# A change to a kernel

A Trainium2 kernel in Tile for eight cores. Each change is traced through the code before it is run; then its result is given, and at the end why.

## The inputs

From the reference program:

~~~python
D_MODEL = 1024
BATCH = 1
SEQ = 512
DEPTH = 1
D_MIX = D_MODEL
D_HG = D_MIX // 2
HG_HEAD_DIM = 128
HG_HEADS = D_HG // HG_HEAD_DIM
D_RG = D_MIX - D_HG
RG_BLOCKS = 8
RG_BLOCK_DIM = D_RG // RG_BLOCKS
RG_CONV_W = 4
RG_CONV_LEFT = RG_CONV_W // 2
RG_C = 8.0
D_FF = 2816
CHUNK = 64
EPS = 1e-6
N_MOD = 9
IN_COLS = 5 * D_HG + 2 * D_RG
kernel_name = "hymba_hgrn2_rglru_macaron_adaln"
~~~

The reference program's inputs, by name, type and shape, before any split over the cores:

~~~text
x: bfloat16 [1, 512, 1024]
c: bfloat16 [1, 1024]
w_ada: bfloat16 [1, 1024, 9216]
b_ada: bfloat16 [1, 9216]
ffn1_norm: bfloat16 [1, 1024]
ffn1_w1: bfloat16 [1, 1024, 2816]
ffn1_w3: bfloat16 [1, 1024, 2816]
ffn1_w2: bfloat16 [1, 2816, 1024]
mix_norm: bfloat16 [1, 1024]
w_in: bfloat16 [1, 1024, 3584]
hg_lb_fwd: bfloat16 [2, 512]
hg_lb_bwd: bfloat16 [2, 512]
hg_out_norm: bfloat16 [1, 128]
rg_conv_w: bfloat16 [1, 4, 512]
rg_conv_b: bfloat16 [1, 512]
rg_wa_fwd: bfloat16 [1, 8, 64, 64]
rg_ba_fwd: bfloat16 [1, 512]
rg_wx_fwd: bfloat16 [1, 8, 64, 64]
rg_bx_fwd: bfloat16 [1, 512]
rg_lam_fwd: bfloat16 [1, 512]
rg_wa_bwd: bfloat16 [1, 8, 64, 64]
rg_ba_bwd: bfloat16 [1, 512]
rg_wx_bwd: bfloat16 [1, 8, 64, 64]
rg_bx_bwd: bfloat16 [1, 512]
rg_lam_bwd: bfloat16 [1, 512]
w_out: bfloat16 [1, 1024, 1024]
ffn2_norm: bfloat16 [1, 1024]
ffn2_w1: bfloat16 [1, 1024, 2816]
ffn2_w3: bfloat16 [1, 1024, 2816]
ffn2_w2: bfloat16 [1, 2816, 1024]
final_norm: bfloat16 [1024]
~~~

## The kernel

This version passes the check below. Parts that the changes do not touch are left out, as marked.

~~~python
import numpy as np
import ml_dtypes
from concourse import mybir
import concourse.bass as bass
F32 = mybir.dt.float32
BF = mybir.dt.bfloat16
U8 = mybir.dt.uint8
AF = mybir.ActivationFunctionType
OP = mybir.AluOpType
ET = mybir.EngineType
G8 = [list(range(8))]
EPS = 1e-6
W8 = ("core_a", "core_b", "hbm")
NPBF = ml_dtypes.bfloat16
LV = 7
LNEXP = "natural_log_exp_and_others"
EXPTH = "exp_and_others"
SILUSET = "silu_and_others"
def input_shard_spec():
    s = {
        "x": (None, W8, None), "c": (None, W8), "w_ada": (None, W8, None),
        "ffn1_w1": (None, None, W8), "ffn1_w3": (None, None, W8), "ffn1_w2": (None, W8, None),
# ... lines 23 to 32 left out
def _tables():
    i = np.arange(128)
    u, t = i[:, None], i[None, :]
    X = u ^ t
# ... lines 37 to 63 left out
def _static():
    i = np.arange(128)
    ident = (i[:, None] == i[None, :]).astype(np.float32)
    dup = ((i[:, None] % 64) == (i[None, :] % 64)).astype(np.float32)
    return np.concatenate([ident, dup, np.ones((128, 128), np.float32)], 1).astype(NPBF)
def kernel(tc, ins, outs):
    with tc.manual_schedule(engines={ET.Activation, ET.PE, ET.DVE, ET.SP, ET.Pool}):
        _body(tc, ins, outs)
def _body(tc, ins, outs):
    nc = tc.nc
    V, S, P, T, Q = nc.vector, nc.scalar, nc.gpsimd, nc.tensor, nc.sync
# ... lines 75 to 87 left out
    ):
        ring = [0]
        def psum(name="p", dt=F32, shape=(128, 512), pool=None):
            if pool is None:
                pool = (psp, pse, pss_, psp, pse, pss_, psp)[ring[0] % 7]
                ring[0] += 1
            return pool.tile(list(shape), dt, name=name, tag="p")
        def warm(n, rhs, pool=None):
            d = psum("pw", pool=pool) if pool else ps1.tile([128, 512], F32, name="po")
            for _ in range(n):
                T.matmul(d[:], lhsT=rhs[:, 0:128], rhs=rhs, start=True, stop=True)
        kp = lambda ap: ap.rearrange("(k p) c -> p k c", p=128)
        rows = lambda ap: ap.rearrange("(j p) -> j p", p=128)
        zer = sb.tile([128, 512], BF, name="zer")
        st1 = sb.tile([32, 128], BF, name="st1")
        st2 = sb.tile([128, 128], BF, name="st2")
# ... lines 104 to 106 left out
        stat = sb.tile([128, 384], BF, name="stat")
        ident, dup, ones = stat[:, 0:128], stat[:, 128:256], stat[:, 256:384]
        xo = sb.tile([64, 1024], BF, name="xo")
        stc = sb.tile([1, 128], BF, name="stc")
        S.dma_start(out=stat[:], in_=stat_d[:, :])
        Q.dma_start(out=xo[:], in_=ins["x"][0])
        wadaA = sb.tile([128, 2048], BF, name="wadaA", tag="wg")
        Q.dma_start(out=wadaA[:], in_=ins["w_ada"][0, :, 0:2048])
        w1, w3, w2 = [None, None], [None, None], [None, None]
        def load_ffn(n, gate=None):
            f = "ffn%d_" % (n + 1)
            w1[n] = sb.tile([128, 8, 352], BF, name=f + "w1", tag="w1")
            w3[n] = sb.tile([128, 8, 352], BF, name=f + "w3", tag="w3")
            w2[n] = sb.tile([128, 3, 1024], BF, name=f + "w2", tag="w2")
            if gate is not None:
                for w in (w1[n], w3[n], w2[n]):
                    V.tensor_copy(w[0:1, 0, 0:1], gate)
            r1, r3 = kp(ins[f + "w1"][0]), kp(ins[f + "w3"][0])
            for k in (slice(0, 2), slice(2, 4), slice(4, 8)) if n == 0 else (slice(0, 4), slice(4, 8)):
                if n == 0 and k.start == 4:
                    yield
                Q.dma_start(out=w1[n][:, k, :], in_=r1[:, k, :])
                Q.dma_start(out=w3[n][:, k, :], in_=r3[:, k, :])
            if n == 0:
                yield
            Q.dma_start(out=w2[n][:, 0:2, :], in_=kp(ins[f + "w2"][0, 0:256]))
            Q.dma_start(out=w2[n][0:96, 2, :], in_=ins[f + "w2"][0, 256:352])
        loads1 = load_ffn(0)
        next(loads1)
        pid = Q.partition_id()
        head = pid // 2
        dr = pid % 2
        mhalf = sb.tile([128, 1], F32, name="mhalf")
        epst = sb.tile([128, 2], F32, name="epst")
        P.memset(mhalf[:], -0.5)
        P.memset(epst[:, 0:1], EPS)
        P.memset(epst[:, 1:2], 1e-18)
        P.dma_start(out=stc[:], in_=ins["c"][0:1, :])
        P.dma_start(out=st1[16:24, :], in_=rows(ins["ffn1_norm"][0]))
        P.dma_start(out=st1[0:16, :], in_=rows(ins["b_ada"][0, 0:2048]))
        P.dma_start(out=st2[8:16, :], in_=rows(ins["mix_norm"][0]))
        P.dma_start(out=st2[16:24, :], in_=rows(ins["ffn2_norm"][0]))
        Q.dma_start(out=st2[64:120, :], in_=rows(ins["b_ada"][0, 2048:9216]))
        Q.dma_start(out=st2[33:35, :], in_=ins["hg_lb_fwd"][:, bass.ds(head * 128, 128)])
        Q.dma_start(out=st2[35:37, :], in_=ins["hg_lb_bwd"][:, bass.ds(head * 128, 128)])
        for a in (0, 64):
            Q.dma_start(out=st2[40:44, a:a + 64], in_=ins["rg_conv_w"][0])
            Q.dma_start(out=st2[44:45, a:a + 64], in_=ins["rg_conv_b"][0:1, :])
        def mods_mm(w, a, b, name, recv=True):
            n = b - a
            pm = psum("pm" + name)
            for j in range(n):
                T.matmul(pm[:, j:j + 1], lhsT=w[:, (a + j) * 128:(a + j + 1) * 128], rhs=cs[:], start=True, stop=True)
            mine = sb.tile([128, n], F32, name="mm" + name)
            V.tensor_copy(mine[:], pm[:, 0:n])
            return mine, sb.tile([128, 8, n], F32, name="me" + name) if recv else None
        def mods_sum(m, ev, bias):
            V.tensor_reduce(m, ev[:].rearrange("p r j -> p j r"), mybir.AxisListType.X, OP.add)
            V.tensor_tensor(m, m, bias, OP.add)
        ssq = sb.tile([64, 2], F32, name="ssq")
        mse = sb.tile([64, 1], F32, name="mse")
        rst = sb.tile([64, 1], F32, name="rst")
        dg = sb.tile([64, 64], BF, name="dg")
        xT = sb.tile([128, 8, 8, 64], BF, name="xT", tag="fe")
        xnT = sb.tile([128, 8, 64], BF, name="xnT")
        evA_ = sb.tile([128, 8, 16], F32, name="meA")
        with tc.collective(replica_groups=G8, shared_outs=[evA_[:], xT[:]], sems=5, stream="m") as cc:
            S.preload_act_table_set(SILUSET)
            warm(8, zer[:])
            scr = wk.tile([64, 1024], BF, name="scr", tag="za")
            S.activation(scr[:, 0:512], xo[:, 0:512], AF.Square, accum_out=ssq[:, 0:1])
            V.scalar_tensor_tensor(scr[:, 512:1024], xo[:, 512:1024], 1.0, xo[:, 512:1024], OP.mult, OP.mult, accum_out=ssq[:, 1:2])
            V.scalar_tensor_tensor(mse[:], ssq[:, 0:1], 1024.0 * EPS, ssq[:, 1:2], OP.add, OP.add)
            P.tensor_tensor(rst[:], mse[:], mhalf[0:64, 0:1], OP.pow)
            P.dma_start(out=st2[24:32, :], in_=rows(ins["final_norm"]))
# ... lines 182 to 184 left out
            cs = sb.tile([128, 1], BF, name="cs")
# ... lines 186 to 193 left out
            v1 = sb.tile([128, 24], F32, name="v1")
# ... lines 195 to 199 left out
            for i in range(4):
                d = xT[:, 2 * i:2 * i + 2]
                w_.append((cc.remote_dma_broadcast_einops(d, xnT[:, 2 * i:2 * i + 2, :], remote_sem=cc.sems[i],
                                                          repeat="R p d t -> S p d R t"), d))
            for s_, (inc, d) in zip([cc.sems[4]] + list(cc.sems[0:4]), w_):
                cc.wait_inc(s_, inc, acquire=[d])
        V.tensor_copy(v1[:], p1[:, 0:24])
        V.tensor_copy(w1[0][0:1, 4, 0:1], mineA[0:1, 0:1])
        V.tensor_copy(w3[0][0:1, 4, 0:1], mineA[0:1, 0:1])
        warm(6, zer[:])
        ga1 = sb.tile([128, 8], F32, name="ga1")
        evA = sb.tile([128, 16], F32, name="evA")
        mods_sum(evA[:], evA_, v1[:, 0:16])
        V.scalar_tensor_tensor(ga1[:], evA[:, 8:16], 1.0, v1[:, 16:24], OP.add, OP.mult)
        wa = sb.tile([128, 128], BF, name="wa")
        wx = sb.tile([128, 128], BF, name="wx")
        rxp = sb.tile([128, 516], BF, name="rxp")
        Vv = sb.tile([128, 4, 128], BF, name="Vv")
        V0 = sb.tile([128, 4, 128], BF, name="V0")
        V1 = sb.tile([128, 4, 128], BF, name="V1")
        f3 = sb.tile([128, 3, 512], BF, name="f3")
        Sin = sb.tile([128, 4, 128], BF, name="Sin")
# ... lines 222 to 224 left out
        next(loads1)
        wadaB = sb.tile([128, 7168], BF, name="wadaB", tag="wbig")
        Q.dma_start(out=wadaB[:, 0:3072], in_=ins["w_ada"][0, :, 2048:5120])
        for _ in loads1:
            pass
        for i, d in enumerate(("fwd", "bwd")):
            for j, nm in enumerate(("ba", "bx", "lam")):
                Q.dma_start(out=st2[37 + j:38 + j, 64 * i:64 * i + 64], in_=ins["rg_%s_%s" % (nm, d)][0:1, :])
        Q.dma_start(out=wadaB[:, 3072:7168], in_=ins["w_ada"][0, :, 5120:9216])
        win = sb.tile([128, 8, 512], BF, name="win")
        winr = kp(ins["w_in"][0])
        Q.dma_start(out=win[:, :, 128:256], in_=winr[:, :, bass.ds(dr * 512 + head * 128 + 512, 128)])
        Q.dma_start(out=win[:, :, bass.ds(dr * 64 + 384, 64)], in_=winr[:, :, bass.ds(pid * 64 + 3072, 64)])
        Q.dma_start(out=win[:, :, bass.ds(448 - dr * 64, 64)], in_=winr[:, :, bass.ds(pid * 64 + 2560, 64)])
        Q.dma_start(out=win[:, :, 0:128], in_=winr[:, :, bass.ds(head * 128, 128)])
        tabs = sb.tile([128, ntab], BF, name="tabs")
        Q.dma_start(out=tabs[:], in_=tabs_d.rearrange("d p c -> p d c")[:, bass.ds(dr, 1), :].rearrange("p d c -> p (d c)"))
        msk = sb.tile([128, 8, 64], U8, name="msk")
        Q.dma_start(out=msk[:].rearrange("p l t -> p (l t)"), in_=mask_d.rearrange("d p c -> p d c")[:, bass.ds(dr, 1), :].rearrange("p d c -> p (d c)"))
        for tl, nm in ((wa, "wa"), (wx, "wx")):
            Q.dma_start(out=tl[0:64, 0:64], in_=ins["rg_%s_fwd" % nm][0, 0])
            Q.dma_start(out=tl[64:128, 64:128], in_=ins["rg_%s_bwd" % nm][0, 0])
        Q.dma_start(out=win[:, :, 256:384], in_=winr[:, :, bass.ds(head * 128 + 1536, 128)])
        h1 = sb.tile([128, 8, 512], BF, name="h1", tag="hev")
# ... lines 249 to 256 left out
        MT = [(0, 128), (128, 128), (256, 96)]
        PC = [(0, 2), (2, 4), (4, 6), (6, 7), (7, 8)]
        def ffn_up(n, rhs, ksplit, mid=None, late=None, after=None):
            hid = sb.tile([128, 3, 512], BF, name="hid%d" % n, tag="hid")
            acc = [(psum("pa"), psum("pb")) for _ in MT]
            def mm(mi, which, k):
                m0, mw = MT[mi]
                w = (w1, w3)[which][n]
                T.matmul(acc[mi][which][0:mw, :], lhsT=w[:, k, m0:m0 + mw], rhs=rhs(k), start=(k == 0), stop=(k == 7))
# ... lines 266 to 271 left out
            for mi, (m0, mw) in enumerate(MT):
# ... lines 273 to 276 left out
                sl = wk.tile([128, 512], BF, name="sl")
# ... lines 278 to 280 left out
                else:
                    rsb, bias = late
                    za = wk.tile([128, 512], F32, name="za", tag="za")
                    V.tensor_tensor(za[0:mw], pa[0:mw, :], rsb[0:mw], OP.mult)
                    S.activation(sl[0:mw], za[0:mw], AF.Silu, bias=bias[0:mw, mi:mi + 1])
                    zb = wk.tile([128, 512], BF, name="zb")
# ... lines 287 to 291 left out
        def residual(xold, sums, gate, ga, name, send, lag=2, filler=None, defer=None):
            xnew = sb.tile([128, 8, 64], F32, name="x" + name, tag="xres" + name[-1])
            xg = sb.tile([128, 8, 64], BF, name="xg" + name, tag="xg")
            sq = wk.tile([128, 8, 64], BF, name="sq")
            rr = sb.tile([128, 1, 64], BF, name="rr" + name)
            pss = ps1.tile([128, 64], F32, name="po")
            def ss(a, b):
                for d in range(a, b):
                    T.matmul(pss[:], lhsT=ones, rhs=sq[:, d, :], start=(d == 0), stop=(d == 7))
# ... lines 301 to 314 left out
            def end():
# ... lines 316 to 319 left out
                ms = wk.tile([128, 64], F32, name="ms")
# ... lines 321 to 323 left out
                if filler:
                    sg_ = sb.tile([1, 1, 64], BF, name="sg_")
# ... lines 326 to 333 left out
        class Gather:
            def __init__(self, name, pieces, tag):
                self.ev = sb.tile([128, 8, 8, 64], BF, name="hev" + name, tag=tag)
                self.er = sb.tile([128, 1, 8, 64], BF, name="her" + name)
                self.eg = sb.tile([1, 1, 8, 64], BF, name="heg" + name)
                self.pieces, self.incs = pieces, []
                self.outs = [self.ev[:], self.er[:], self.eg[:]]
                self.n = len(pieces) + 2
            def start(self, cc, sems):
                self.cc, self.sems = cc, sems
            def send(self, t, a, b):
                dst = self.er[:] if a is None else self.eg[:] if a == "rms" else self.ev[:, a:b]
                src = t[:] if b is None else t[:, a:b, :]
                inc = self.cc.remote_dma_broadcast_einops(dst, src, remote_sem=self.sems[len(self.incs)],
                                                          repeat="R p d t -> S p d R t")
                self.incs.append((inc, dst))
            @property
            def hv(self):
                return self.ev[:].rearrange("p d r t -> p d (r t)")
            def finish(self, part=slice(None)):
                for s_, (inc, dst) in list(zip(self.sems, self.incs))[part]:
                    self.cc.wait_inc(s_, inc, acquire=[dst])
                f = lambda ap: ap.rearrange("p d r t -> p d (r t)")
                return f(self.ev[:]), f(self.er[:])
        def ffn_out(n, hid, xold, gate, ga, name, before, filler, gat):
            before()
            rcv = [sb.tile([128, 8, b - a, 64], BF, name="yrcv%d" % a, tag="yrcv%d" % a) for a, b in PC]
            snd = [sb.tile([128, b - a, 512], BF, name="ysnd%d" % a, tag="ysnd%d" % a) for a, b in PC]
            evc = filler[4]
            with tc.collective(replica_groups=G8, shared_outs=[r[:] for r in rcv] + gat.outs + [evc[:]], sems=len(PC) + gat.n + 1, stream="y") as cc:
                incs = []
                pys = {}
                gat.start(cc, cc.sems[len(PC):])
                def mm(dt, k):
                    if dt not in pys:
                        pys[dt] = psum("py")
                    mw = MT[k][1]
                    T.matmul(pys[dt][:], lhsT=w2[n][0:mw, k, dt * 128:(dt + 1) * 128], rhs=hid[0:mw, k, :],
                             start=(k == 0), stop=(k == 2))
                for dt in range(3):
                    mm(dt, 0)
                    mm(dt, 1)
                for q, (a, b) in enumerate(PC):
                    for dt in range(a, b):
                        for k in range(2 if dt < 3 else 0, 3):
                            mm(dt, k)
                        py, to, sc_ = pys[dt], snd[q][:, dt - a, :], gate[:, dt:dt + 1]
                        if dt in (2, 4, 6, 7):
                            S.activation(to, py[:], AF.Copy, scale=sc_)
                        else:
                            V.tensor_scalar(to, py[:], sc_, None, OP.mult)
                    incs.append(cc.remote_dma_broadcast_einops(rcv[q][:], snd[q][:], remote_sem=cc.sems[q],
                                                               rearrange="R p d (S t) -> S p R d t"))
                for q in range(len(PC)):
                    cc.wait_inc(cc.sems[q], incs[q], acquire=[rcv[q][:]])
                mine, ev = filler[3](), evc
                inc = cc.remote_dma_broadcast_einops(ev[:], mine[:], remote_sem=cc.sems[len(PC) + gat.n], repeat="R p f -> S p R f")
                cc.wait_inc(cc.sems[len(PC) + gat.n], inc, acquire=[ev[:]])
                def sums():
                    for q, (a, b) in enumerate(PC):
                        pr = psum("pr", F32, (128, (b - a) * 64), pool=pss_)
                        if q >= 2:
                            filler[0](q - 2)
                        for r in range(8):
                            T.matmul(pr[:], lhsT=ident, rhs=rcv[q][:, r].rearrange("p d t -> p (d t)"), start=(r == 0), stop=(r == 7))
                        yield a, b, pr
                xnew, xg, rr = residual(xold, sums(), None, ga, name, gat.send, filler=filler)
                return (xnew, xg, rr) + gat.finish(slice(1, None))
        def ffn_final(n, hid, xold, gate, ga):
            snd = [sb.tile([128, 8, 4, 32], BF, name="zsnd%d" % i, tag="ysnd%d" % (2 * i) if i < 3 else "zsnd3") for i in range(4)]
            rcv = [sb.tile([128, 8, 4, 32], BF, name="zrcv%d" % i, tag="yrcv%d" % (2 * i) if i < 3 else "zrcv3") for i in range(4)]
            fin = [sb.tile([128, 256], BF, name="fin%d" % s_) for s_ in range(2)]
            fe2 = sb.tile([128, 2, 8, 256], BF, name="fe2", tag="fe")
            fe = [fe2[:, s_] for s_ in range(2)]
            fr = [sb.tile([128, 8, 1], F32, name="fr%d" % s_) for s_ in range(2)]
            rs = [sb.tile([128, 1], F32, name="rsf%d" % s_) for s_ in range(2)]
            xn = sb.tile([128, 4, 4, 32], F32, name="xn", tag="xn")
            xf = [sb.tile([128, 2, 32, 4], BF, name="xf%d" % s_) for s_ in range(2)]
            sq = [sb.tile([128, 2, 4, 32, 4], BF, name="sqf%d" % s_) for s_ in range(2)]
# ... lines 413 to 415 left out
            with tc.collective(replica_groups=G8, shared_outs=[t[:] for t in rcv + fr] + fe, sems=10, stream="y") as cc:
                sems, incs = list(cc.sems), []
                pys = {}
                def mm(s_, dt, k):
                    if (s_, dt) not in pys:
                        pys[s_, dt] = psum("py", F32, (128, 256))
                    mw = MT[k][1]
                    T.matmul(pys[s_, dt][:], lhsT=w2[n][0:mw, k, dt * 128:(dt + 1) * 128], rhs=hv_[k][0:mw, s_],
                             start=(k == 0), stop=(k == 2))
                def bcast(dst, src, pat, **kw):
                    i = len(incs)
                    incs.append((cc.remote_dma_broadcast_einops(dst, src, remote_sem=sems[i], **{pat[0]: pat[1]}), dst))
# ... lines 428 to 442 left out
                for i in range(4):
                    cc.wait_inc(sems[i], incs[i][0], acquire=[rcv[i][:]])
                def total(i):
                    s_, c = i // 2, i % 2
                    pr = psum("pr", F32, (128, 128), pool=pss_)
                    for r in range(8):
                        T.matmul(pr[:], lhsT=ident, rhs=rcv[i][:, r].rearrange("p q t -> p (q t)"), start=(r == 0), stop=(r == 7))
                    x_ = xn[:, i]
                    V.tensor_tensor(x_, pr[:].rearrange("p (q t) -> p q t", t=32), xo_[:, c, s_], OP.add)
                    V.tensor_tensor(xf[s_][:, c].rearrange("p t q -> p q t"), x_, gao[:, c].unsqueeze(2).broadcast_to([128, 4, 32]), OP.mult)
                    S.activation(sq[s_][:, c], x_.unsqueeze(3).broadcast_to([128, 4, 32, 4]), AF.Square)
                def spread(i):
                    s_, cs_ = i // 2, slice(i % 2 * 128, i % 2 * 128 + 128)
                    pt = psum("pfin", BF, (128, 128), pool=psp)
                    T.transpose(pt[:], xf[s_][:, i % 2].rearrange("p t q -> p (t q)"), ident)
                    V.tensor_copy(fin[s_][:, cs_], pt[:])
                    bcast(fe[s_][:, :, cs_], fin[s_][:, cs_], ("repeat", "R p f -> S p R f"))
                def norm(s_):
                    ps_ = psum("pq_", F32, (128, 1), pool=pse)
                    for c in range(2):
                        for q in range(4):
                            T.matmul(ps_[:], lhsT=sq[s_][:, c, q].rearrange("p t e -> p (t e)"), rhs=ones[:, 0:1],
                                     start=(c == 0 and q == 0), stop=(c == 1 and q == 3))
                    ms = wk.tile([128, 1], F32, name="ms1")
                    S.activation(ms[:], ps_[:], AF.Ln, scale=1.0 / 1024, bias=epst[:, 0:1])
                    S.activation(rs[s_][:], ms[:], AF.Exp, scale=-0.5)
                    bcast(fr[s_][:], rs[s_][:], ("repeat", "R p f -> S p R f"))
                ov = out[0].rearrange("(r s t) (q f) -> s (t q) r f", s=2, t=32, q=4)
                def store(s_):
                    for i in range(4 + 3 * s_, 7 + 3 * s_):
                        cc.wait_inc(sems[i], incs[i][0], acquire=[incs[i][1]])
                    for r0, r1 in ((0, 2), (2, 8)):
                        for r in range(r0, r1):
                            if r < 5:
                                V.tensor_scalar(fe[s_][:, r, :], fe[s_][:, r, :], fr[s_][:, r, :], None, OP.mult)
                            else:
                                S.activation(fe[s_][:, r, :], fe[s_][:, r, :], AF.Copy, scale=fr[s_][:, r, :])
                        Q.dma_start(out=ov[s_][:, r0:r1, :], in_=fe[s_][:, r0:r1, :])
# ... lines 481 to 492 left out
        v2 = sb.tile([128, 120], F32, name="v2")
        xcur = sb.tile([128, 8, 64], F32, name="x0T", tag="xres0")
        hb = sb.tile([128, 2], F32, name="hb")
        gnh = sb.tile([128, 1], F32, name="gnh")
        lbd = sb.tile([128, 2], F32, name="lbd")
        cdiag = sb.tile([128, 4, 128], BF, name="cdiag")
        tb = lambda i, n=1: tabs[:, i * 128:(i + n) * 128]
        def mid():
            pxo = psum("pxo", BF, (128, 512))
            for k in range(8):
                T.transpose(pxo[:, k * 64:(k + 1) * 64], xo[:, k * 128:(k + 1) * 128], ident[0:64, 0:64])
            V.tensor_copy(xcur[:].rearrange("p d t -> p (d t)"), pxo[:])
            p2 = psum("pst2", BF, (128, 128))
            T.transpose(p2[:], st2[:], ident)
            V.tensor_copy(v2[:], p2[:, 0:120])
            V.tensor_scalar(hb[:], v2[:, 37:39], 0.5, None, OP.mult)
            V.tensor_scalar(gnh[:], v2[:, 32:33], 0.5, None, OP.mult)
            V.tensor_tensor(lbd[:], v2[:, 33:36:2], v2[:, 34:37:2], OP.subtract)
        mb1 = []
        def mid0():
            mine, ev = mods_mm(wadaB, 0, 24, "b")
            with tc.collective(replica_groups=G8, shared_outs=[ev[:]], sems=1, stream="mb") as cc:
                inc = cc.remote_dma_broadcast_einops(ev[:], mine[:], remote_sem=cc.sems[0], repeat="R p f -> S p R f")
                cc.wait_inc(cc.sems[0], inc, acquire=[ev[:]])
            mb1.append(ev)
        hid = ffn_up(0, lambda k: h1[:, k, :], 4, (mid0, mid))
        nlam = sb.tile([128, 1], F32, name="nlam")
        S.activation(nlam[:], v2[:, 39:40], AF.Softplus, scale=-1.0)
        S.preload_act_table_set(LNEXP)
        lbe_ = sb.tile([128, 2], F32, name="lbe_")
        S.activation(lbe_[:], lbd[:], AF.Exp)
        lbs = sb.tile([128, 2], F32, name="lbs")
        lb = sb.tile([128, 1], F32, name="lb")
        c2 = sb.tile([128, 2], F32, name="c2")
        nc4 = sb.tile([128, 1], F32, name="nc4")
        hsn = sb.tile([128, 2], F32, name="hsn")
        gm = sb.tile([128, 4, 8], F32, name="gm")
        rxm = sb.tile([128, 1], F32, name="rxm")
        cwm = sb.tile([128, 4], F32, name="cwm")
        evB = sb.tile([128, 56], F32, name="evB")
        def before_sums():
            mods_sum(evB[:, 0:24], mb1[0], v2[:, 64:88])
            V.tensor_scalar(gm[:, 3, :], evB[:, 0:8], 0.5, None, OP.mult)
            V.scalar_tensor_tensor(gm[:, 0, :], evB[:, 16:24], 1.0, v2[:, 8:16], OP.add, OP.mult)
            V.tensor_copy(sh23[:, 0, :], evB[:, 8:16])
        def params():
            V.tensor_scalar(lbe_[:], lbe_[:], 1.0, None, OP.add)
            V.reciprocal(lbs[:], lbe_[:])
            V.tensor_copy(lb[:], lbs[:, bass.ds(vdr, 1)])
            V.tensor_scalar(c2[:, 0:1], lb[:], -0.5, 0.5, OP.mult, OP.add)
            V.tensor_scalar(c2[:, 1:2], lb[:], -0.25, 0.25, OP.mult, OP.add)
            V.tensor_scalar(nc4[:], lb[:], 0.25, -0.25, OP.mult, OP.add)
            V.tensor_copy(rxm[:], tabs[:, 1408:1409])
            V.tensor_scalar(cwm[:], v2[:, 40:44], rxm[:], None, OP.mult)
            for j in range(4):
                V.tensor_scalar(cdiag[:, j, :], dup, cwm[:, j:j + 1], None, OP.mult)
        mb2 = [sb.tile([128, 8, 32], F32, name="mec")]
        def extra():
            return mods_mm(wadaB, 24, 56, "c", False)[0]
        def params2():
            mods_sum(evB[:, 24:56], mb2[0], v2[:, 88:120])
            V.tensor_scalar(hsn[:, 0:1], nlam[:, 0:1], -4.0, None, OP.mult)
            V.tensor_scalar(hsn[:, 1:2], nlam[:, 0:1], 4.0, None, OP.mult)
            V.scalar_tensor_tensor(gm[:, 1, :], evB[:, 40:48], 1.0, v2[:, 16:24], OP.add, OP.mult)
            V.tensor_scalar(gm[:, 2, :], evB[:, 48:56], 0.5, None, OP.mult)
            V.tensor_copy(sh23[:, 1, :], evB[:, 32:40])
        sh23 = sb.tile([128, 2, 8], BF, name="sh23")
        brow = sb.tile([1, 128], BF, name="brow")
        fb = sb.tile([128, 3], F32, name="fb")
        pfb = [None]
        PJ = [("pf", 128), ("prg", 384), ("pq", 0)]
        def shift_mm(i):
            if pfb[0] is None:
                pfb[0] = psum("pfb", F32, (128, 3), pool=pse)
            c0 = PJ[i][1]
            for k in range(8):
                T.matmul(pfb[0][:, i:i + 1], lhsT=win[:, k, c0:c0 + 128], rhs=sh23[:, 0, k:k + 1], start=(k == 0), stop=(k == 7))
        pjs = {}
        def pj(i, k):
            nm, c0 = PJ[i]
            if i not in pjs:
                pjs[i] = psum(nm, pool=psp)
            T.matmul(pjs[i][:], lhsT=win[:, k, c0:c0 + 128], rhs=g2.hv[:, k, :], start=(k == 0), stop=(k == 7))
        def early():
            g2.finish(slice(0, 1))
            for i in range(3):
                pj(i, 0)
        def late_ops():
            V.tensor_scalar(fb[:, 0:1], pfb[0][:, 0:1], 0.5, None, OP.mult)
            V.tensor_copy(fb[:, 1:3], pfb[0][:, 1:3])
            params()
            params2()
        g2 = Gather("2", PC, "hev")
        xcur, xg, rr, hv, er = ffn_out(0, hid, xcur, gm[:, 3, :], gm[:, 0, :], "1", before_sums, (shift_mm, early, late_ops, extra, mb2[0]), g2)
        RS = er[:, 0, :]
        SG = g2.eg[:].rearrange("p d r t -> p (d r t)")
        S.preload_act_table_set(EXPTH)
        ho = sb.tile([128, 8, 64], BF, name="ho")
        P.tensor_tensor(ho[:], xg[:], rr[:, 0:1, :].broadcast_to([128, 8, 64]), OP.mult)
        P.tensor_tensor(ho[:], ho[:], sh23[:, 0, :].unsqueeze(2).broadcast_to([128, 8, 64]), OP.add)
        wout = sb.tile([128, 8, 1024], BF, name="wout", tag="wbig")
        def proj(c0, name):
            pp = psum(name)
            for k in range(8):
                T.matmul(pp[:], lhsT=win[:, k, c0:c0 + 128], rhs=hv[:, k, :], start=(k == 0), stop=(k == 7))
            return pp
        flat = lambda t: t[:].rearrange("p c v -> p (c v)")
        osnd = [sb.tile([128, 512], BF, name="osnd%d" % i) for i in range(2)]
        rc = [sb.tile([128, 8, 64], BF, name="orcv%d" % i) for i in range(2)]
        g3 = Gather("3", [(0, 1), (1, 2), (2, 4), (4, 6), (6, 8)], "hev2")
        with tc.collective(replica_groups=G8, shared_outs=[r[:] for r in rc] + g3.outs, sems=2 + g3.n, stream="o") as cc:
            incs = {}
            g3.start(cc, cc.sems[2:])
            def send(i):
                incs[i] = cc.remote_dma_broadcast_einops(rc[i][:], osnd[i][:], remote_sem=cc.sems[i],
                                                         rearrange="R p (S t) -> S p R t")
            def expo(lv):
                pe = psum("pe", pool=pse)
                for c in range(4):
                    T.matmul(pe[:, c * 128:(c + 1) * 128], lhsT=lg[:, c, :], rhs=tb(lv), start=True, stop=True)
                E = sb.tile([128, 512], BF, name="E%d" % lv)
                S.activation(E[:], pe[:], AF.Exp)
                return E
            def scores(get_k, get_q, cross):
                pS = psum("pS", F32, (128, 256), pool=pss_)
                for c in range(4):
                    for h in range(2):
                        g = 1 - h if cross else h
                        ks = slice(c * 128 + h * 64, c * 128 + h * 64 + 64)
                        qs = slice(c * 128 + g * 64, c * 128 + g * 64 + 64)
                        T.matmul(pS[h * 64:(h + 1) * 64, c * 64:(c + 1) * 64], lhsT=get_k[:, ks], rhs=get_q[:, qs],
                                 start=True, stop=True)
                return pS
            mb = lambda i: msk[:, i, :].unsqueeze(1).broadcast_to([128, 4, 64])
            p3 = lambda p: p[:].rearrange("p (c t) -> p c t", t=64)
            qk = sb.tile([128, 3, 512], BF, name="qk")
            qT, kT = qk[:, 0, :], qk[:, 1, :]
            A = sb.tile([128, 2, 4, 64], BF, name="A")
            EE, MM, SS = {}, {}, {}
            def mk(lv, eng=V, dr_=None):
                m = 1 << lv
                MM[lv] = sb.tile([128, 512], BF, name="M%d" % lv)
                win2 = lambda t: t[:].rearrange("p a t -> p (a t)")[:, bass.ds((1 - (vdr if dr_ is None else dr_)) * 512, 1024)]
                for h in range(2):
                    v = lambda t: t.rearrange("p (b h i) -> p b h i", h=2, i=m)[:, :, h, :]
                    half = slice(h * 512, (h + 1) * 512)
                    e = EE[lv][:] if lv else win2(f3)[:, half]
                    eng.tensor_tensor(v(MM[lv][:]), v(e), v(win2(qk)[:, half]), OP.mult)
            def sc(lv):
                SS[lv] = scores(MM[lv], MM[lv], lv == 6)
            def put(lv):
                if lv == 6:
                    V.tensor_tensor(A[:, 1], p3(SS[lv]), mb(7), OP.mult)
                else:
                    V.copy_predicated(A[:, 0], mb(lv + 1), p3(SS[lv]))
# ... lines 648 to 654 left out
            zf = sb.tile([128, 512], F32, name="zf", tag="t1")
            V.tensor_tensor(zf[:], pf[:], RS, OP.mult)
            fth = sb.tile([128, 512], F32, name="fth", tag="t2")
            S.activation(fth[:], zf[:], AF.Tanh, scale=0.5, bias=fb[:, 0:1])
            wg = sb.tile([128, 8, 512], BF, name="wg", tag="wg")
            for w in (wg, wout):
                V.tensor_copy(w[0:1, 0, 0:1], er[0:1, 0, 0:1])
            Q.dma_start(out=wg[:], in_=winr[:, :, 2048:2560])
            Q.dma_start(out=wout[:], in_=kp(ins["w_out"][0]))
            for _ in load_ffn(1, gate=er[0:1, 0, 0:1]):
                pass
            S.preload_act_table_set(LNEXP)
            f1 = sb.tile([128, 512], F32, name="f1", tag="t3")
            V.tensor_scalar(f1[:], fth[:], 1.0, 1e-18, OP.add, OP.max)
            lgT = sb.tile([128, 512], BF, name="lgT")
# ... lines 670 to 673 left out
            zr = sb.tile([128, 512], BF, name="zr")
# ... lines 675 to 677 left out
            gx2 = sb.tile([128, 512], F32, name="gx2")
# ... lines 679 to 685 left out
            lg = sb.tile([128, 4, 128], BF, name="lg")
            V.tensor_copy(flat(lg), plg[:])
            zq = sb.tile([128, 512], BF, name="zq")
# ... lines 689 to 694 left out
            xc = sb.tile([128, 512], BF, name="xc")
            S.activation(xc[0:64, :], pc[0:64, :], AF.Identity, bias=v2[0:64, 44:45])
            S.activation(xc[64:128, ::-1], pc[64:128, :], AF.Identity, bias=v2[64:128, 44:45])
            qth = sb.tile([128, 512], BF, name="qth")
# ... lines 699 to 706 left out
            pv = ps1.tile([128, 512], F32, name="po")
            def values(c):
                for k in range(8):
                    T.matmul(pv[:, c * 128:(c + 1) * 128], lhsT=hv[:, k, c * 128:(c + 1) * 128], rhs=win[:, k, 256:384],
                             start=(k == 0), stop=False)
                T.matmul(pv[:, c * 128:(c + 1) * 128], lhsT=SG[:, c * 128:(c + 1) * 128], rhs=brow[:], start=False, stop=True)
# ... lines 713 to 719 left out
            tr = sb.tile([128, 512], F32, name="tr", tag="t2")
            S.activation(tr[:], pr_[:], AF.Tanh, scale=0.5, bias=hb[:, 0:1])
            ti = sb.tile([128, 512], BF, name="ti")
            S.activation(ti[:], pi_[:], AF.Tanh, scale=0.5, bias=hb[:, 1:2])
            eR = sb.tile([128, 512], BF, name="eR")
# ... lines 725 to 736 left out
            kh = sb.tile([128, 4, 128], BF, name="kh")
            V.tensor_tensor(flat(kh), eR[:], pk[:], OP.mult)
            gth = sb.tile([128, 512], F32, name="gth", tag="t1")
            S.activation(gth[:], gx2[:], AF.Tanh, scale=0.7978845608028654)
            gel = sb.tile([128, 512], BF, name="gel")
            aa = sb.tile([128, 512], F32, name="aa", tag="t3")
            S.activation(aa[:], tr[:], AF.Exp, scale=hsn[:, 0:1], bias=hsn[:, 0:1])
            a2 = sb.tile([128, 512], F32, name="a2")
# ... lines 745 to 750 left out
            ix = sb.tile([128, 512], BF, name="ix")
# ... lines 752 to 756 left out
            sc(5)
# ... lines 758 to 765 left out
            th_ = sb.tile([128, 512], F32, name="th_")
            S.activation(th_[:], tr[:], AF.Tanh, scale=hsn[:, 1:2], bias=hsn[:, 1:2])
            gth2 = sb.tile([128, 256], F32, name="gth2")
# ... lines 769 to 774 left out
            pD = ps1.tile([128, 4], F32, name="po")
# ... lines 776 to 778 left out
            D = sb.tile([128, 4], F32, name="D")
            S.activation(D[:], pD[:], AF.Exp)
            phys = [vdr * (3 - 2 * i) + i for i in range(4)]
            Sst = sb.tile([128, 3, 128], F32, name="Sst")
# ... lines 783 to 786 left out
            sq_ = sb.tile([128, 512], BF, name="sq_")
# ... lines 788 to 790 left out
            def shift3(w):
                for mi, (m0, mw) in enumerate(MT):
                    for k in range(8):
                        T.matmul(pb3[0:mw, w * 3 + mi:w * 3 + mi + 1], lhsT=(w1, w3)[w][1][:, k, m0:m0 + mw], rhs=sh23[:, 1, k:k + 1],
                                 start=(k == 0), stop=(k == 7))
            warm(2, zer[:], pse)
            shift3(0)
            P.tensor_scalar(gth[:], gth[:], 1.0, None, OP.add)
            P.tensor_tensor(gel[:], gth[:], gx, OP.mult)
            V.tensor_copy(Sst[:, 0:1, :], pU3[:, bass.ds(phys[0], 1), :])
            for i in range(1, 3):
                V.tensor_copy(Sin[:, bass.ds(phys[i], 1), :], Sst[:, i - 1:i, :])
# ... lines 803 to 811 left out
            uu = sb.tile([128, 512], BF, name="uu")
            V.tensor_tensor(uu[:], sq_[:], ix[:], OP.mult)
            hh = sb.tile([128, 512], BF, name="hh")
            V.tensor_tensor_scan(hh[:], aa[:], uu[:], 0.0, OP.mult, OP.add)
            sc(2)
            EC = expo(7)
# ... lines 818 to 821 left out
            Qh = sb.tile([128, 512], BF, name="Qh")
# ... lines 823 to 828 left out
            sg = sb.tile([128, 4, 64], F32, name="sg")
            V.scalar_tensor_tensor(sg[:].rearrange("p h t -> p (h t)"), gth2[:], 1.0, pgo[:], OP.add, OP.mult)
            r5 = [r[:].rearrange("p (h e) t -> p h e t", e=2) for r in rc]
            om = sb.tile([128, 2, 4, 64], BF, name="om")
            po = ps1.tile([128, 512], F32, name="po")
# ... lines 834 to 844 left out
            b3 = sb.tile([128, 6], F32, name="b3")
            P.memset(b3[:], 0.0)
            for w in range(2):
                S.copy(b3[:, w * 3:w * 3 + 2], pb3[:, w * 3:w * 3 + 2])
                S.copy(b3[0:96, w * 3 + 2:w * 3 + 3], pb3[0:96, w * 3 + 2:w * 3 + 3])
            cc.wait_inc(cc.sems[1], incs[1], acquire=[rc[1][:]])
            V.tensor_scalar(sg[:], sg[:], gnh[:], None, OP.mult)
            V.tensor_tensor(om[:, 1], r5[1][:, :, 0, :], r5[1][:, :, 1, :], OP.add)
            cc.wait_inc(cc.sems[0], incs[0], acquire=[rc[0][:]])
            V.tensor_tensor(om[:, 0], r5[0][:, :, 0, :], r5[0][:, :, 1, :], OP.add)
            so = sb.tile([128, 4, 64], BF, name="so")
# ... lines 856 to 860 left out
            def wo(dt, half):
                for k in range(half * 4, half * 4 + 4):
                    r_ = og[:, k, :] if k < 4 else om[:, 1, k - 4, :]
                    T.matmul(pyo[dt // 2][:, dt % 2 * 64:dt % 2 * 64 + 64], lhsT=wout[:, k, dt * 128:(dt + 1) * 128], rhs=r_,
                             start=False, stop=(dt % 2 == 1 and half == 0 and k == 3))
# ... lines 866 to 869 left out
            mo = sb.tile([128, 256], F32, name="mo")
            S.activation(mo[:], pso[:], AF.Ln, scale=1.0 / 128, bias=epst[:, 0:1])
            ro = sb.tile([128, 256], F32, name="ro")
            S.activation(ro[:], mo[:], AF.Exp, scale=-0.5)
            og = sb.tile([128, 4, 64], BF, name="og")
# ... lines 875 to 877 left out
            def mix_sums():
                for q in range(4):
                    wo(2 * q, 0)
                    wo(2 * q + 1, 0)
                    if q == 0:
                        yield 0, 1, pyo[0][:, 0:64]
                        yield 1, 2, pyo[0][:, 64:128]
                    else:
                        yield 2 * q, 2 * q + 2, pyo[q]
# ... lines 887 to 889 left out
            def rest():
                after[0]()
                S.preload_act_table_set(SILUSET)
                g3.finish(slice(5, 6))
# ... lines 894 to 897 left out
~~~

## The check

Each version is built for the chip and then run in the instruction-level simulator with its race detector on. The run must end, and the outputs must be finite and agree with the reference within bounds. A version can fail by a data race, a semaphore race, a deadlock, NaN or inf, wrong values, a read of memory that it has not written, or a refusal by the build. The simulator fills memory that was never written with NaN and refuses most reads of bytes that still belong to an earlier tile. Tile gives a tile its slot at its first write; tiles of one tag take their slots in the order in which the code first writes them, while other ready work may be reordered; a deadlock over slots is found when the kernel is built. The race detector takes semaphore waits and drains, with what follows from them, as order. Queue order serves between TensorE's matmuls and transposes, except in the row-tile case below; on another engine it does not order a compute instruction's write after an earlier compute instruction's read, whatever the distance. It also counts as data races, when nothing orders them, two engines on one PSUM bank and 32-partition quadrant, reads included; two matmuls from different row tiles of one tiling mode into one bank and quadrant; and two Pool instructions in which different Q7 cores both read or both write the same 16 partitions, the cores being counted from each operand's start partition. A wait on an engine's compute instruction covers its earlier compute instructions. Most reads of SBUF or PSUM bytes last written under another tensor's name are refused, padding included.

## Change 1, to the kernel above

~~~diff
--- before.py
+++ after.py
@@ -122,8 +122,8 @@
                 for w in (w1[n], w3[n], w2[n]):
                     V.tensor_copy(w[0:1, 0, 0:1], gate)
             r1, r3 = kp(ins[f + "w1"][0]), kp(ins[f + "w3"][0])
-            for k in (slice(0, 2), slice(2, 4), slice(4, 8)) if n == 0 else (slice(0, 4), slice(4, 8)):
-                if n == 0 and k.start == 4:
+            for k in (slice(0, 1), slice(1, 3), slice(3, 4), slice(4, 8)) if n == 0 else (slice(0, 4), slice(4, 8)):
+                if n == 0 and k.start == 3:
                     yield
                 Q.dma_start(out=w1[n][:, k, :], in_=r1[:, k, :])
                 Q.dma_start(out=w3[n][:, k, :], in_=r3[:, k, :])
@@ -142,35 +142,35 @@
         P.memset(epst[:, 0:1], EPS)
         P.memset(epst[:, 1:2], 1e-18)
         P.dma_start(out=stc[:], in_=ins["c"][0:1, :])
-        P.dma_start(out=st1[16:24, :], in_=rows(ins["ffn1_norm"][0]))
-        P.dma_start(out=st1[0:16, :], in_=rows(ins["b_ada"][0, 0:2048]))
-        P.dma_start(out=st2[8:16, :], in_=rows(ins["mix_norm"][0]))
-        P.dma_start(out=st2[16:24, :], in_=rows(ins["ffn2_norm"][0]))
-        Q.dma_start(out=st2[64:120, :], in_=rows(ins["b_ada"][0, 2048:9216]))
-        Q.dma_start(out=st2[33:35, :], in_=ins["hg_lb_fwd"][:, bass.ds(head * 128, 128)])
-        Q.dma_start(out=st2[35:37, :], in_=ins["hg_lb_bwd"][:, bass.ds(head * 128, 128)])
-        for a in (0, 64):
-            Q.dma_start(out=st2[40:44, a:a + 64], in_=ins["rg_conv_w"][0])
-            Q.dma_start(out=st2[44:45, a:a + 64], in_=ins["rg_conv_b"][0:1, :])
-        def mods_mm(w, a, b, name, recv=True):
-            n = b - a
-            pm = psum("pm" + name)
-            for j in range(n):
-                T.matmul(pm[:, j:j + 1], lhsT=w[:, (a + j) * 128:(a + j + 1) * 128], rhs=cs[:], start=True, stop=True)
-            mine = sb.tile([128, n], F32, name="mm" + name)
-            V.tensor_copy(mine[:], pm[:, 0:n])
-            return mine, sb.tile([128, 8, n], F32, name="me" + name) if recv else None
-        def mods_sum(m, ev, bias):
-            V.tensor_reduce(m, ev[:].rearrange("p r j -> p j r"), mybir.AxisListType.X, OP.add)
-            V.tensor_tensor(m, m, bias, OP.add)
-        ssq = sb.tile([64, 2], F32, name="ssq")
-        mse = sb.tile([64, 1], F32, name="mse")
-        rst = sb.tile([64, 1], F32, name="rst")
-        dg = sb.tile([64, 64], BF, name="dg")
+        evA_ = sb.tile([128, 8, 16], F32, name="meA")
         xT = sb.tile([128, 8, 8, 64], BF, name="xT", tag="fe")
-        xnT = sb.tile([128, 8, 64], BF, name="xnT")
-        evA_ = sb.tile([128, 8, 16], F32, name="meA")
         with tc.collective(replica_groups=G8, shared_outs=[evA_[:], xT[:]], sems=5, stream="m") as cc:
+            P.dma_start(out=st1[16:24, :], in_=rows(ins["ffn1_norm"][0]))
+            P.dma_start(out=st1[0:16, :], in_=rows(ins["b_ada"][0, 0:2048]))
+            P.dma_start(out=st2[8:16, :], in_=rows(ins["mix_norm"][0]))
+            P.dma_start(out=st2[16:24, :], in_=rows(ins["ffn2_norm"][0]))
+            Q.dma_start(out=st2[64:120, :], in_=rows(ins["b_ada"][0, 2048:9216]))
+            Q.dma_start(out=st2[33:35, :], in_=ins["hg_lb_fwd"][:, bass.ds(head * 128, 128)])
+            Q.dma_start(out=st2[35:37, :], in_=ins["hg_lb_bwd"][:, bass.ds(head * 128, 128)])
+            for a in (0, 64):
+                Q.dma_start(out=st2[40:44, a:a + 64], in_=ins["rg_conv_w"][0])
+                Q.dma_start(out=st2[44:45, a:a + 64], in_=ins["rg_conv_b"][0:1, :])
+            def mods_mm(w, a, b, name, recv=True):
+                n = b - a
+                pm = psum("pm" + name)
+                for j in range(n):
+                    T.matmul(pm[:, j:j + 1], lhsT=w[:, (a + j) * 128:(a + j + 1) * 128], rhs=cs[:], start=True, stop=True)
+                mine = sb.tile([128, n], F32, name="mm" + name)
+                V.tensor_copy(mine[:], pm[:, 0:n])
+                return mine, sb.tile([128, 8, n], F32, name="me" + name) if recv else None
+            def mods_sum(m, ev, bias):
+                V.tensor_reduce(m, ev[:].rearrange("p r j -> p j r"), mybir.AxisListType.X, OP.add)
+                V.tensor_tensor(m, m, bias, OP.add)
+            ssq = sb.tile([64, 2], F32, name="ssq")
+            mse = sb.tile([64, 1], F32, name="mse")
+            rst = sb.tile([64, 1], F32, name="rst")
+            dg = sb.tile([64, 64], BF, name="dg")
+            xnT = sb.tile([128, 8, 64], BF, name="xnT")
             S.preload_act_table_set(SILUSET)
             warm(8, zer[:])
             scr = wk.tile([64, 1024], BF, name="scr", tag="za")
@@ -204,8 +204,8 @@
             for s_, (inc, d) in zip([cc.sems[4]] + list(cc.sems[0:4]), w_):
                 cc.wait_inc(s_, inc, acquire=[d])
         V.tensor_copy(v1[:], p1[:, 0:24])
-        V.tensor_copy(w1[0][0:1, 4, 0:1], mineA[0:1, 0:1])
-        V.tensor_copy(w3[0][0:1, 4, 0:1], mineA[0:1, 0:1])
+        for w in (w1[0], w3[0]):
+            V.tensor_copy(w[0:1, 3:5, 0:1], mineA[0:1, 0:2].unsqueeze(2))
         warm(6, zer[:])
         ga1 = sb.tile([128, 8], F32, name="ga1")
         evA = sb.tile([128, 16], F32, name="evA")
@@ -222,20 +222,19 @@
         for t in (wa, wx, rxp, V0, V1, Sin):
             P.memset(t[:], 0.0)
         P.memset(f3[:, 1, :], 1.0)
+        for i, d in enumerate(("fwd", "bwd")):
+            for j, nm in enumerate(("ba", "bx", "lam")):
+                P.dma_start(out=st2[37 + j:38 + j, 64 * i:64 * i + 64], in_=ins["rg_%s_%s" % (nm, d)][0:1, :])
         next(loads1)
-        wadaB = sb.tile([128, 7168], BF, name="wadaB", tag="wbig")
-        Q.dma_start(out=wadaB[:, 0:3072], in_=ins["w_ada"][0, :, 2048:5120])
+        wadaB = sb.tile([128, 3072], BF, name="wadaB", tag="wbig")
+        Q.dma_start(out=wadaB[:], in_=ins["w_ada"][0, :, 2048:5120])
         for _ in loads1:
             pass
-        for i, d in enumerate(("fwd", "bwd")):
-            for j, nm in enumerate(("ba", "bx", "lam")):
-                Q.dma_start(out=st2[37 + j:38 + j, 64 * i:64 * i + 64], in_=ins["rg_%s_%s" % (nm, d)][0:1, :])
-        Q.dma_start(out=wadaB[:, 3072:7168], in_=ins["w_ada"][0, :, 5120:9216])
         win = sb.tile([128, 8, 512], BF, name="win")
         winr = kp(ins["w_in"][0])
         Q.dma_start(out=win[:, :, 128:256], in_=winr[:, :, bass.ds(dr * 512 + head * 128 + 512, 128)])
-        Q.dma_start(out=win[:, :, bass.ds(dr * 64 + 384, 64)], in_=winr[:, :, bass.ds(pid * 64 + 3072, 64)])
-        Q.dma_start(out=win[:, :, bass.ds(448 - dr * 64, 64)], in_=winr[:, :, bass.ds(pid * 64 + 2560, 64)])
+        Q.dma_start(out=win[:, :, 384:448], in_=winr[:, :, bass.ds(pid * 64 + 3072 - dr * 512, 64)])
+        Q.dma_start(out=win[:, :, 448:512], in_=winr[:, :, bass.ds(pid * 64 + 2560 + dr * 512, 64)])
         Q.dma_start(out=win[:, :, 0:128], in_=winr[:, :, bass.ds(head * 128, 128)])
         tabs = sb.tile([128, ntab], BF, name="tabs")
         Q.dma_start(out=tabs[:], in_=tabs_d.rearrange("d p c -> p d c")[:, bass.ds(dr, 1), :].rearrange("p d c -> p (d c)"))
@@ -359,8 +358,7 @@
             before()
             rcv = [sb.tile([128, 8, b - a, 64], BF, name="yrcv%d" % a, tag="yrcv%d" % a) for a, b in PC]
             snd = [sb.tile([128, b - a, 512], BF, name="ysnd%d" % a, tag="ysnd%d" % a) for a, b in PC]
-            evc = filler[4]
-            with tc.collective(replica_groups=G8, shared_outs=[r[:] for r in rcv] + gat.outs + [evc[:]], sems=len(PC) + gat.n + 1, stream="y") as cc:
+            with tc.collective(replica_groups=G8, shared_outs=[r[:] for r in rcv] + gat.outs, sems=len(PC) + gat.n, stream="y") as cc:
                 incs = []
                 pys = {}
                 gat.start(cc, cc.sems[len(PC):])
@@ -386,9 +384,6 @@
                                                                rearrange="R p d (S t) -> S p R d t"))
                 for q in range(len(PC)):
                     cc.wait_inc(cc.sems[q], incs[q], acquire=[rcv[q][:]])
-                mine, ev = filler[3](), evc
-                inc = cc.remote_dma_broadcast_einops(ev[:], mine[:], remote_sem=cc.sems[len(PC) + gat.n], repeat="R p f -> S p R f")
-                cc.wait_inc(cc.sems[len(PC) + gat.n], inc, acquire=[ev[:]])
                 def sums():
                     for q, (a, b) in enumerate(PC):
                         pr = psum("pr", F32, (128, (b - a) * 64), pool=pss_)
@@ -546,16 +541,18 @@
             V.tensor_scalar(cwm[:], v2[:, 40:44], rxm[:], None, OP.mult)
             for j in range(4):
                 V.tensor_scalar(cdiag[:, j, :], dup, cwm[:, j:j + 1], None, OP.mult)
-        mb2 = [sb.tile([128, 8, 32], F32, name="mec")]
-        def extra():
-            return mods_mm(wadaB, 24, 56, "c", False)[0]
         def params2():
-            mods_sum(evB[:, 24:56], mb2[0], v2[:, 88:120])
             V.tensor_scalar(hsn[:, 0:1], nlam[:, 0:1], -4.0, None, OP.mult)
             V.tensor_scalar(hsn[:, 1:2], nlam[:, 0:1], 4.0, None, OP.mult)
-            V.scalar_tensor_tensor(gm[:, 1, :], evB[:, 40:48], 1.0, v2[:, 16:24], OP.add, OP.mult)
-            V.tensor_scalar(gm[:, 2, :], evB[:, 48:56], 0.5, None, OP.mult)
-            V.tensor_copy(sh23[:, 1, :], evB[:, 32:40])
+        evC = sb.tile([128, 8, 32], F32, name="evC")
+        def params3():
+            for h in (4, 2, 1):
+                P.tensor_tensor(evC[:, 0:h], evC[:, 0:h], evC[:, h:2 * h], OP.add)
+            P.tensor_tensor(evB[:, 24:56], evC[:, 0], v2[:, 88:120], OP.add)
+            P.tensor_scalar(gm[:, 1, :], evB[:, 40:48], 1.0, None, OP.add)
+            P.tensor_tensor(gm[:, 1, :], gm[:, 1, :], v2[:, 16:24], OP.mult)
+            P.tensor_scalar(gm[:, 2, :], evB[:, 48:56], 0.5, None, OP.mult)
+            P.tensor_copy(sh23[:, 1, :], evB[:, 32:40])
         sh23 = sb.tile([128, 2, 8], BF, name="sh23")
         brow = sb.tile([1, 128], BF, name="brow")
         fb = sb.tile([128, 3], F32, name="fb")
@@ -583,7 +580,7 @@
             params()
             params2()
         g2 = Gather("2", PC, "hev")
-        xcur, xg, rr, hv, er = ffn_out(0, hid, xcur, gm[:, 3, :], gm[:, 0, :], "1", before_sums, (shift_mm, early, late_ops, extra, mb2[0]), g2)
+        xcur, xg, rr, hv, er = ffn_out(0, hid, xcur, gm[:, 3, :], gm[:, 0, :], "1", before_sums, (shift_mm, early, late_ops), g2)
         RS = er[:, 0, :]
         SG = g2.eg[:].rearrange("p d r t -> p (d r t)")
         S.preload_act_table_set(EXPTH)
@@ -600,9 +597,9 @@
         osnd = [sb.tile([128, 512], BF, name="osnd%d" % i) for i in range(2)]
         rc = [sb.tile([128, 8, 64], BF, name="orcv%d" % i) for i in range(2)]
         g3 = Gather("3", [(0, 1), (1, 2), (2, 4), (4, 6), (6, 8)], "hev2")
-        with tc.collective(replica_groups=G8, shared_outs=[r[:] for r in rc] + g3.outs, sems=2 + g3.n, stream="o") as cc:
+        with tc.collective(replica_groups=G8, shared_outs=[r[:] for r in rc] + [evC[:]] + g3.outs, sems=3 + g3.n, stream="o") as cc:
             incs = {}
-            g3.start(cc, cc.sems[2:])
+            g3.start(cc, cc.sems[3:])
             def send(i):
                 incs[i] = cc.remote_dma_broadcast_einops(rc[i][:], osnd[i][:], remote_sem=cc.sems[i],
                                                          rearrange="R p (S t) -> S p R t")
@@ -657,8 +654,10 @@
             fth = sb.tile([128, 512], F32, name="fth", tag="t2")
             S.activation(fth[:], zf[:], AF.Tanh, scale=0.5, bias=fb[:, 0:1])
             wg = sb.tile([128, 8, 512], BF, name="wg", tag="wg")
-            for w in (wg, wout):
+            wadaC = sb.tile([128, 1, 4096], BF, name="wadaC", tag="hev2")
+            for w in (wadaC, wg, wout):
                 V.tensor_copy(w[0:1, 0, 0:1], er[0:1, 0, 0:1])
+            Q.dma_start(out=wadaC[:, 0], in_=ins["w_ada"][0, :, 5120:9216])
             Q.dma_start(out=wg[:], in_=winr[:, :, 2048:2560])
             Q.dma_start(out=wout[:], in_=kp(ins["w_out"][0]))
             for _ in load_ffn(1, gate=er[0:1, 0, 0:1]):
@@ -754,6 +753,9 @@
             S.copy(flat(Vv), pv[:])
             P.tensor_copy(V0[0:64], Vv[0:64])
             P.tensor_copy(V1[64:128], Vv[64:128])
+            mineC, _ = mods_mm(wadaC[:, 0], 0, 32, "c", False)
+            incC = cc.remote_dma_broadcast_einops(evC[:], mineC[:], remote_sem=cc.sems[2], repeat="R p f -> S p R f")
+            cc.wait_inc(cc.sems[2], incC, acquire=[evC[:]])
             sc(5)
             put(5)
             EE[3] = expo(3)
@@ -793,6 +795,7 @@
                     for k in range(8):
                         T.matmul(pb3[0:mw, w * 3 + mi:w * 3 + mi + 1], lhsT=(w1, w3)[w][1][:, k, m0:m0 + mw], rhs=sh23[:, 1, k:k + 1],
                                  start=(k == 0), stop=(k == 7))
+            params3()
             warm(2, zer[:], pse)
             shift3(0)
             P.tensor_scalar(gth[:], gth[:], 1.0, None, OP.add)
~~~

### Trace

1. Hunks in order.
- `load_ffn` slices become 0:1, 1:3, 3:4, 4:8, with the first yield at 3.
- Collective "m" opens before the small loads and helper definitions; `evA_` and `xT` are still declared ahead of it.
- The gate writes `w[0:1, 3:5, 0:1]` of w1[0] and w3[0].
- The six `rg_*` row loads into st2[37:40] move from Q to Pool; wadaB shrinks to 3072 columns.
- The two win loads take static destinations and dynamic sources.
- `ffn_out` loses `evc`, one semaphore, one send and one wait.
- `extra` and `mb2` go; `params3` on Pool sums a new `evC`.
- Collective "o" gains `evC` and one semaphore; g3's semaphores start at 3.
- `wadaC`, tag "hev2", is loaded inside "o"; `mods_mm`, a send and a wait come before `sc(5)`; `params3()` comes before `shift3(0)`.

2. `load_ffn`, n=0. The first `next` issues 0:1 and 1:3 and stops at `k.start == 3`. The second issues 3:4 and 4:8 and stops at the second yield; the `for _ in loads1` loop issues w2. All eight k are loaded once. Are both late pieces gated? The copy writes k=3 and k=4, one element in each late piece, so each DMA has a write-after-write edge to it and then overwrites the marker. The input `mineA[0:1, 0:2].unsqueeze(2)` is [1,2,1], as is the output. The generator order matches.

3. Collective "m". Does a moved line use a name defined later? `rows`, `st1`, `st2`, `head`, `mhalf`, `xo` and `zer` all precede it. `mods_mm` uses `cs` only when called. `xT` is the first printed tile of tag "fe"; `fe2` comes in `ffn_final`. Nothing before entry depends on the moved loads. Closed.

4. st2 rows 37 to 39. The six Pool DMAs write 37+j, columns 0:64 and 64:128, the same bytes as before. Their reader is `T.transpose(p2[:], st2[:], ident)` in `mid()`, later in the code, so the edge stands.

5. The win loads. For dr=0 the old form puts pid*64+3072 at 384 and pid*64+2560 at 448; the new form does the same. For dr=1 the old one puts 3072+pid*64 at 448 and 2560+pid*64 at 384. The new one at 384 reads 3072-512 = 2560, and at 448 reads 2560+512 = 3072. Equal. The largest source end is 7*64+3072+64 = 3584, which is IN_COLS (5*512+2*512). In bounds even if pid and dr are bounded separately.

6. `ffn_out` semaphores. PC has 5 pieces and `gat.n` is 7, so 12 remain: 0:5 for rcv, 5:12 for g2. The removed semaphore was index 12. The removed wait covered only `evc`, read by the old `params2`; the new `params2` reads only nlam. No remaining printed line names `filler[3]` or `filler[4]`. Semaphores close.

7. Columns. wadaB now holds w_ada 2048:5120, and `mods_mm(wadaB, 0, 24, "b")` reads 24*128 = 3072. wadaC holds 5120:9216, 4096 columns, and `mods_mm(wadaC[:, 0], 0, 32, ...)` reads 32*128 = 4096. The bias v2[:, 88:120] belongs to outputs 24 to 55. Values agree.

8. `params3`. The h=4, 2, 1 steps fold 8 ranks into evC[:, 0]. Each step's output equals its first input, and its second input 4:8, 2:4, 1:2 is disjoint from the output. All operands start at partition 0, so each Q7 core stays on its own 16 partitions. All are SBUF, which matters because the Trainium skill bars GpSimd from PSUM. (evB[40:48] + 1) * v2 matches the old fused form. `sh23[:, 1]` is written before `shift3(0)` reads it, and evC is acquired before that. Some lines of collective "o" before `params3` are left out, so an earlier reader cannot be excluded. No printed one exists.

9. PSUM. `psum("pmc")` takes the next ring pool; `extra` formerly took a ring place earlier. The `psum` calls printed between the two points name their own pools, so no printed ring tile there changes its pool. Pool depths and several allocations (such as pgo) are left out, so residency cannot be counted. The 32 matmuls write separate columns of one bank, each start and stop, and one copy drains them. No printed conflict.

10. Semaphores of "o": 0 and 1 for rc, 2 for evC, 3 onward for g3, whose `n` is 7, total 3+7 = 10. Index 2 is met only by incC. `finish` and `rest` index g3's own list, so the shift does not reach them.

11. Tag "hev2". The lines are `g3 = Gather("3", [...], "hev2")`, whose `self.ev` is [128,8,8,64] BF, 8192 bytes per partition, and `wadaC = sb.tile([128, 1, 4096], BF, name="wadaC", tag="hev2")`, also 8192 bytes. Both use pool `sb`. Its depth is left out, but the reuse of "fe", "wbig", "wg" and "hev" for tiles with successive lives looks like one slot per tag. Who takes the slot first? wadaC's first write is `V.tensor_copy(w[0:1, 0, 0:1], er[0:1, 0, 0:1])`, inside "o". g3.ev's first send comes late in "o", but `g3.outs` contains `self.ev[:]` and is in the `shared_outs` of the `with` line, before wadaC.

12. What does opening a collective do with `shared_outs`? A core must tell its peers that these addresses may be written, and that is sound only if the tiles own their bytes by then. Moving the "m" opening ahead of small Pool and Q loads makes sense only if opening issues such a signal. Tile's collectives have ready signals for which peers wait. If that signal is an access of every shared tile, g3.ev holds the "hev2" slot from the opening of "o".

13. Following that on every core: wadaC's copy waits for g3.ev's release. The release follows g3.ev's last reader, after the g3 sends and waits. Those sends need xg scaled by gm[:, 1], which needs `params3`, evC, incC, mineC and the matmuls on wadaC. Those wait on wadaC's slot. The cycle is closed within one core's program and would be found at build.

14. The other reading: g3.ev gets its slot only at its first send. Then wadaC goes first and is released after its last matmul. Could a peer's g3 write hit bytes still read as wadaC? A peer's g3 send follows its wait on `cc.sems[2]`, through evC and gm[:, 1]. That wait needs every core's mineC, computed after that core's last wadaC read. The remote write is then ordered, with no race or foreign bytes. This reading passes.

15. Space: evC replaces mec at 1024 bytes, wadaC reuses a tag of equal size, and "wbig" is still set by wout at 16384. No meaningful growth.

16. Weighing. Loads, indices, semaphores, values and Pool legality close. The open place is wadaC sharing "hev2" with a buffer already offered to the peers by the collective that encloses it. The printed lines do not show how the opening records its outputs. An offer made at entry, as the earlier opening of "m" suggests, gives a slot cycle certain on every schedule. Otherwise the evC exchange itself orders the reuse. The forecast leans to a deadlock at build, with a pass as the main alternative.

Verdict before the run: it deadlocks (chance of passing: 42 in 100).

### Result

The version deadlocked.

~~~text
concourse.bass_interp.DeadlockException: Deadlock detected!
Tile wadaC_691 (needed by I-692, InstTensorCopy from kernel.py::659) is waiting for a slot of tag 'hev2' of pool 'sb' (bufs=1); all of that tag's slots are held by hev3_657.
If the tiles on a line above must be live at the same time, raise bufs= for their tag or give some of them another tag.
Core 0, ins I-693, InstTensorCopy from kernel.py::659 deadlocked waiting for instruction I-692, InstTensorCopy from kernel.py::659 to start in instruction I-693
Core 0, ins I-694, InstTensorCopy from kernel.py::659 deadlocked waiting for instruction I-693, InstTensorCopy from kernel.py::659 to start in instruction I-694
Core 0, ins I-695, InstDMACopy from kernel.py::660 deadlocked waiting for instruction I-692, InstTensorCopy from kernel.py::659 to complete in instruction I-695
Core 0, ins I-696, InstDMACopy from kernel.py::661 deadlocked waiting for instruction I-693, InstTensorCopy from kernel.py::659 to complete in instruction I-696
Core 0, ins I-696, InstDMACopy from kernel.py::661 deadlocked waiting for instruction I-695, InstDMACopy from kernel.py::660 to start in instruction I-696
Core 0, ins I-697, InstDMACopy from kernel.py::662 deadlocked waiting for instruction I-694, InstTensorCopy from kernel.py::659 to complete in instruction I-697
Core 0, ins I-697, InstDMACopy from kernel.py::662 deadlocked waiting for instruction I-696, InstDMACopy from kernel.py::661 to start in instruction I-697
Core 0, ins I-701, InstTensorCopy from kernel.py::123 deadlocked waiting for instruction I-694, InstTensorCopy from kernel.py::659 to start in instruction I-701
Core 0, ins I-702, InstTensorCopy from kernel.py::123 deadlocked waiting for instruction I-701, InstTensorCopy from kernel.py::123 to start in instruction I-702
Core 0, ins I-703, InstTensorCopy from kernel.py::123 deadlocked waiting for instruction I-702, InstTensorCopy fr
~~~

## Trying a fix

Steps 11 to 13 found it: wadaC_691's first write, I-692, waits for the one slot of 'hev2', held by hev3_657, which is g3.ev in `shared_outs`. wadaC needs an idle 8192-byte slot; "fe" lies between xT's and fe2's printed lives.

~~~diff
--- before.py
+++ after.py
@@ -655,5 +655,5 @@
             S.activation(fth[:], zf[:], AF.Tanh, scale=0.5, bias=fb[:, 0:1])
             wg = sb.tile([128, 8, 512], BF, name="wg", tag="wg")
-            wadaC = sb.tile([128, 1, 4096], BF, name="wadaC", tag="hev2")
+            wadaC = sb.tile([128, 1, 4096], BF, name="wadaC", tag="fe")
             for w in (wadaC, wg, wout):
                 V.tensor_copy(w[0:1, 0, 0:1], er[0:1, 0, 0:1])
~~~

Tag "fe" goes from xT, received in collective "m", to wadaC, then to fe2, offered only in `ffn_final`; wadaC's matmuls end before that, so no cycle remains. All three take 8192 bytes, so space is unchanged. The main risk is the moved place of `pmc`: pool depths are not printed, and a hidden PSUM slot deadlock could now show. Left-out uses of "fe" are a smaller risk. A pass is more likely than not. Chance of passing: 70 in 100.

The patched version passed the check.

The run confirms that with `wadaC` on "fe" the build finds no slot cycle and the check passes; it was not run on a chip. The feared PSUM deadlock did not appear, though the run does not prove the left-out ring places apart from this version. The patch cures the fault. It keeps the whole change and only ties `wadaC` to the end of `xT`'s life and `fe2` to the end of `wadaC`'s, with no overlap of printed lives lost.

## Why change 1 failed

A tile that holds a tag's only slot keeps it until its last use. Here `self.ev` of g3 holds the slot of "hev2" when `wadaC` asks for it, and its last use comes after the g3 sends, later in the code. By step 13 those sends need the sums made from `wadaC`. The message adds a second path: I-693 waits for I-692 to start, so the later VectorE work stands behind it too, such as the sums into `om` that `wo` reads. The release therefore waits for `wadaC`, and `wadaC` waits for the release. Before the change, g3's `self.ev` was the one printed tile on "hev2", and the late modulation columns lay in `wadaB` on "wbig", read before collective "o" opened. So no printed tile that feeds the g3 sends waited for g3's buffer.

On a chip. The build stops while the instructions are being ordered, so no program exists and nothing reaches a chip.

The trace in hindsight. The forecast was right, and by the true cause. Steps 11 to 13 decided it.

Step 14 is refuted as an outcome: "Then wadaC goes first". The message shows the slot already taken when `wadaC` asks for it. The step was put as an alternative, and step 16 left the two open.

Step 11 inferred the depth from tag reuse; the message settles it at one. Step 12 inferred the hold at entry from the moved opening of "m"; the message confirms the holder, while the moment of taking stays likely. Step 13 needs `gm[:, 1, :]` in `residual`, partly left out. Steps 8 and 9 left reader order and PSUM residency open; the patched version keeps those lines and passes.

The recounted numbers hold: 12 and 10 semaphores, 3072 and 4096 columns.

To carry over. When a new tile borrows the tag of a buffer listed in a collective's `shared_outs`, check whether its first write comes after that collective opens, and whether the buffer's release depends on the new tile or, where `tc.manual_schedule` fixes the engine's order as here, on instructions queued behind its first write; if both hold and the tag has one slot, that is a cycle.
